# A change to a kernel

A Trainium2 kernel in Tile for eight cores. Each change is traced through the code before it is run; then its result is given, and at the end why.

## The inputs

From the reference program:

~~~python
D_MODEL = 1024
BATCH = 1
SEQ = 512
DEPTH = 2
GRID_W = 64
CTX_LEN = 256
HEAD_DIM = 64
NA_HEADS = 6
NA_WIN_R = 8
NA_WIN_C = 16
SG_GROUPS = 4
SG_CHUNK = 128
GQA_Q_HEADS = 6
GQA_KV_HEADS = 2
Q_BLOCK = 128
ROPE_THETA = 10000.0
D_A = NA_HEADS * HEAD_DIM
D_B = SG_GROUPS * HEAD_DIM
D_C = GQA_Q_HEADS * HEAD_DIM
D_MIX = D_A + D_B + D_C
D_KV_C = GQA_KV_HEADS * HEAD_DIM
IN_SIZES = (D_A, D_A, D_A, 2 * D_B, D_C, D_KV_C, D_KV_C)
D_IN = 3 * D_A + 2 * D_B + D_C + 2 * D_KV_C
D_FF = int(math.ceil(8 * D_MODEL / 3 / 256)) * 256
N_MOD = 6
ALPHA = (2 * DEPTH) ** 0.25
BETA = (8 * DEPTH) ** -0.25
LN_EPS = 1e-6
kernel_name = "hybrid_na_sgmlp_gqa_deepnorm_prefix"
_drawn_inputs = setup_float32
def setup_float32(seed: int = 0) -> dict:
    key = jax.random.key(0)
    ks = jax.random.split(key, 24)
    n = jax.random.normal
    f = jnp.float32
    return {
        "x": n(ks[0], (BATCH, SEQ, D_MODEL), f),
        "c": n(ks[1], (BATCH, D_MODEL), f),
        "ctx": n(ks[2], (BATCH, CTX_LEN, D_MODEL), f),
        "c_ctx": n(ks[3], (D_MODEL,), f),
        "w_mod": n(ks[4], (DEPTH, D_MODEL, N_MOD * D_MODEL), f) * (0.5 * D_MODEL ** -0.5),
        "b_mod": n(ks[5], (DEPTH, N_MOD * D_MODEL), f) * 0.02,
        "w_in": n(ks[6], (DEPTH, D_MODEL, D_IN), f) * D_MODEL ** -0.5,
        "rpb": n(ks[7], (DEPTH, NA_HEADS, 2 * NA_WIN_R - 1, 2 * NA_WIN_C - 1), f) * 0.02,
        "w_s": n(ks[8], (DEPTH, SG_GROUPS, SG_CHUNK, SG_CHUNK), f) * SG_CHUNK ** -0.5,
        "b_s": n(ks[9], (DEPTH, SG_GROUPS, SG_CHUNK), f) * 0.02,
        "g_sgu": 1.0 + 0.02 * n(ks[10], (DEPTH, D_B), f),
        "g_q": 1.0 + 0.02 * n(ks[11], (DEPTH, HEAD_DIM), f),
        "g_k": 1.0 + 0.02 * n(ks[12], (DEPTH, HEAD_DIM), f),
        "g_out": 1.0 + 0.02 * n(ks[13], (DEPTH, D_MIX), f),
        "w_o": n(ks[14], (DEPTH, D_MIX, D_MODEL), f) * (D_MIX ** -0.5 * BETA),
        "ln1_g": 1.0 + 0.02 * n(ks[15], (DEPTH, D_MODEL), f),
        "ln1_b": 0.02 * n(ks[16], (DEPTH, D_MODEL), f),
        "w_ffn_in": n(ks[17], (DEPTH, D_MODEL, 2 * D_FF), f) * D_MODEL ** -0.5,
        "w_ffn_out": n(ks[18], (DEPTH, D_FF, D_MODEL), f) * (D_FF ** -0.5 * BETA),
        "ln2_g": 1.0 + 0.02 * n(ks[19], (DEPTH, D_MODEL), f),
        "ln2_b": 0.02 * n(ks[20], (DEPTH, D_MODEL), f),
    }
def setup_float32(seed=0):
    import zlib
    import numpy as np
    out = dict(_drawn_inputs(seed))
    spreads = {}
    factors = {'b_mod': 3.26, 'rpb': 8.0, 'b_s': 8.0, 'g_sgu': 8.0, 'g_q': 8.0, 'g_k': 8.0, 'g_out': 8.0}
    for name, (base, spread) in spreads.items():
        noise = np.random.default_rng([zlib.crc32(name.encode()), seed]).standard_normal(out[name].shape)
        drawn = base * np.exp(spread * noise) if base else spread * noise
        out[name] = jnp.asarray(drawn.astype(out[name].dtype))
    for name, factor in factors.items():
        out[name] = (out[name] * factor).astype(out[name].dtype)
    return out
def setup_inputs():
    return {k: jnp.asarray(v).astype(jnp.bfloat16) for k, v in setup_float32(0).items()}
~~~

## The kernel

This version passes the check below. Parts that the changes do not touch are left out, as marked.

~~~python
import contextlib
import numpy as np
import concourse.bass as bass
from concourse import mybir
BF = mybir.dt.bfloat16
H = mybir.dt.float16
F32 = mybir.dt.float32
ALU = mybir.AluOpType
ACT = mybir.ActivationFunctionType
AX = mybir.AxisListType
G8 = [list(range(8))]
EPS = 1e-6
# ... lines 13 to 25 left out
def const_tables():
# ... lines 27 to 41 left out
    C = np.zeros((8, 96, 2, 2, 16), np.float32)
    S = np.zeros((8, 96, 2, 2, 16), np.float32)
    C[:, 64:] = 1.0
    C[:, :64, :, 0] = C[:, :64, :, 1] = cos.reshape(8, 64, 2, 16)
    S[:, :64, :, 0] = -sin.reshape(8, 64, 2, 16)
    S[:, :64, :, 1] = sin.reshape(8, 64, 2, 16)
    CS = np.stack([C.reshape(8, 96, 64), S.reshape(8, 96, 64)], 2)
    return J, mask, np.ascontiguousarray(CS)
def kernel(tc, ins, outs):
# ... lines 51 to 53 left out
    V, A, P, D = nc.vector, nc.scalar, nc.gpsimd, nc.sync
# ... lines 55 to 62 left out
    with (
        tc.sbuf_pool(name="cst", bufs=1) as cst,
        tc.sbuf_pool(name="wts", bufs=1) as wts,
        tc.sbuf_pool(name="act", bufs=1) as act,
        tc.sbuf_pool(name="wk", bufs=1) as wk,
        tc.psum_pool(name="psS", bufs=2) as psS,
        tc.psum_pool(name="psB", bufs=4) as psB,
        contextlib.ExitStack() as stack,
        contextlib.ExitStack() as stack2,
    ):
        def bank2(name):
            return psS.tile([128, 2, 512], F32, tag="S", name=name)
        def bank1(name, dt=F32):
            return psB.tile([128, 512 if dt == F32 else 1024], dt, tag="B", name=name)
        stack.enter_context(tc.manual_schedule(engines={mybir.EngineType.PE, mybir.EngineType.SP}))
        def gather(parts, stream=None):
            trig = []
            with tc.collective(replica_groups=G8, shared_outs=[p[0] for p in parts], sems=len(parts),
                               stream=stream) as cc:
                incs = []
                for (dst, src, pat), sem in zip(parts, cc.sems):
                    if pat is None:
                        incs.append(cc.remote_dma_broadcast_einops(dst, src, remote_sem=sem,
                                                                   rearrange="R P S F -> S P R F"))
                    else:
                        incs.append(cc.remote_dma_broadcast_einops(dst, src, remote_sem=sem, repeat=pat))
                    trig.append(cc.last_trigger)
# ... lines 90 to 92 left out
        def after(dma, trig):
            tc.add_manual_dep(dma.ins, trig.ins.name, SYNC, reason="weights stream behind the exchange")
# ... lines 95 to 98 left out
        xtok = act.tile([96, 1024], BF, name="xtok", tag="big", bufs=5)
        D.dma_start(out=xtok[0:64, :], in_=ins["x"][0])
        P.dma_start(out=xtok[64:96, :], in_=ins["ctx"][0])
# ... lines 102 to 104 left out
        def load_wm(l, j):
            t = wts.tile([128, 8, 256], BF, name=f"wm{l}{j}", tag="wm", bufs=2)
# ... lines 107 to 112 left out
        def load_brow(l):
            ds = []
            for j in range(3):
                lj = l * 3 + j
                dst = brow[0][:] if lj == 0 else brow[1][2 * lj - 2:2 * lj, :]
                if lj:
                    ds.append(D.dma_start(out=dst, in_=ins["b_mod"][l, bass.ds(pid * 256 + j * 2048, 256)].rearrange(
# ... lines 120 to 138 left out
        load_rr(0, P, nc.gpsimd.partition_id())
# ... lines 140 to 160 left out
        def warm(bank, n):
            for _ in range(2 * n):
                mm(bank[:, 0:256], lhsT=ident[:], rhs=wz[:], start=True, stop=True)
        th = wk.tile([16, 2, 128], F32, tag="fa", bufs=2, name="th")
# ... lines 165 to 173 left out
        pt = bank1("pt", H)
# ... lines 175 to 178 left out
        def bias_cols(i):
            n = (2, 10)[i]
            pb = bank1(f"pb{i}", BF)
# ... lines 182 to 200 left out
        def mod_blocks(name, blocks, defer=False):
            nb = len(blocks)
            ps = bank1(f"pm{name}")
# ... lines 204 to 210 left out
            for bi, (l, j) in enumerate(blocks):
                c0 = l * 6 + j * 2
                ready = V.tensor_tensor(snd[:, bi * 2:bi * 2 + 2, :], pv[:, bi * 2:bi * 2 + 2, :],
                                bcol[:, c0:c0 + 2].unsqueeze(2).to_broadcast([128, 2, 2]), op=ALU.add)
            rcv = cst.tile([128, 8, nb * 4], F32, name=f"mr{name}")
            tr = gather([(rcv[:], snd[:].rearrange("p a v -> p (a v)"), "R p f -> S p R f")])
            late = lambda: mod_cols(blocks, rcv)
            if defer:
                return (tr, late, ready)
            late()
            return tr
# ... lines 222 to 227 left out
        for d_ in [late_k] + load_win(0, [(768, 1152), (0, 384)]):
            after(d_, ready_a)
        p2 = (pid % 2) * 64
        p4 = (pid % 4) * 32
        def load_small(l):
            ds = []
            ds.append(D.dma_start(out=wsr[0:64, l], in_=ins["w_s"][l, :, bass.ds(p2, 64), :].rearrange("g p q -> p g q")))
            ds.append(D.dma_start(out=wsr[64:96, l],
                                  in_=ins["w_s"][l, :, bass.ds(p4, 32), :].rearrange("g p q -> p g q")))
            with nc.allow_non_contiguous_dma(reason="small bias load"):
                ds.append(D.dma_start(out=bsr[0:64, l], in_=ins["b_s"][l, :, bass.ds(p2, 64)].rearrange("g p -> p g")))
                ds.append(D.dma_start(out=bsr[64:96, l], in_=ins["b_s"][l, :, bass.ds(p4, 32)].rearrange("g p -> p g")))
# ... lines 240 to 243 left out
        def ln_gen(u, n, name, box, bank=None, tg=""):
            sq = wk.tile([128, 8, n], BF, tag=f"sq{n}{tg}", name=f"sq{name}")
            V.tensor_tensor(sq[:], u, u, op=ALU.mult)
            yield
            st = bank(f"st{name}")[:, 0] if bank else bank1(f"st{name}")
# ... lines 249 to 251 left out
            for k in range(8):
                mm(sv[:, 1, :], lhsT=ones[:], rhs=sq[:, k], start=(k == 0), stop=(k == 7))
# ... lines 254 to 266 left out
            box.append(d[:])
# ... lines 268 to 275 left out
        def expand(key, col):
            t = cst.tile([128, 8, 32], H, name=f"ex{key}".replace("(", "").replace(")", "").replace(", ", "_").replace("'", ""),
                         tag=f"ex{key[0]}{key[2]}")
            P.tensor_copy(t[:], col.unsqueeze(2).to_broadcast([128, 8, 32]))
# ... lines 280 to 296 left out
        def step(g):
            return next(g, StopIteration) is not StopIteration
        def fast(g):
            with tc.high_priority():
                return step(g)
        def drain(*gs):
            for g in gs:
                while fast(g):
                    pass
        biasb, wsx, wsc = [], [], []
        def bias_setup(l):
            pr_ = bank1(f"prr{l}", BF)
# ... lines 309 to 313 left out
            biasb.append(bb)
            pbks = []
            for q in range(2):
# ... lines 317 to 321 left out
                pbks.append(pbk)
                yield
            for q, pbk in enumerate(pbks):
                for b in range(2):
                    c0 = q * 32 + b * 16
                    V.tensor_tensor(
                        bb[:].rearrange("p a i c -> p (a i) c")[:, :, c0:c0 + 16],
                        pbk[:, b, 0:384].rearrange("p (c a) -> p a c", a=24),
                        maskt[:, c0:c0 + 16].unsqueeze(1).to_broadcast([128, 24, 16]), op=ALU.add)
                yield
        h = act.tile([128, 8, 96], H, tag="h", bufs=2, name="h0")
        A.activation(bag[:, 2:3], bag[:, 1:2], ACT.Ln, bias=epsc[0:96])
        A.activation(bag[:, 3:4], bag[:, 2:3], ACT.Exp, scale=-0.5)
        xh0 = act.tile([96, 1024], H, tag="big", bufs=5, name="xh0")
        V.tensor_scalar(xh0[:], xtok[:], bag[:, 0:1], bag[:, 3:4], op0=ALU.subtract, op1=ALU.mult)
        pxh = bank1("pxh", H)
        warm(bank1("pwm"), 1)
        for k in range(8):
            tp(pxh[:, k * 96:(k + 1) * 96], xh0[:, k * 128:(k + 1) * 128], identh[0:96, 0:96])
        px = bank1("px", BF)
        for k in range(8):
            tp(px[:, k * 96:(k + 1) * 96], xtok[:, k * 128:(k + 1) * 128], ident[0:96, 0:96])
        xT = act.tile([128, 8, 96], H, tag="xT", bufs=2, name="xT0")
        xhT = wk.tile([128, 8, 96], H, tag="rB", bufs=2, name="xhT0")
        V.tensor_copy(xhT[:].rearrange("p k t -> p (k t)"), pxh[:, 0:768])
        cols_a()
        m0 = modg[0, 0]
        ks = 6
        for k in range(ks, 8):
            for v, (a, b) in enumerate(((0, 64), (64, 96))):
                A.activation(h[:, k, a:b], xhT[:, k, a:b], ACT.Identity, bias=m0[:, 0, v, k:k + 1], scale=m0[:, 1, v, k:k + 1])
        for half, op in ((1, ALU.mult), (0, ALU.add)):
            for v, (a, b) in enumerate(((0, 64), (64, 96))):
                V.tensor_tensor(h[:, 0:ks, a:b], (xhT if half else h)[:, 0:ks, a:b],
                                m0[:, half, v, 0:ks].unsqueeze(2).to_broadcast([128, ks, b - a]), op=op)
        A.copy(xT[:].rearrange("p k t -> p (k t)"), px[:, 0:768])
        ropeC, ropeS = [], []
        def rope_tables(l, e):
            rc = cst.tile([96, 8, 64], F32, name=f"rc{l}")
            rsn = cst.tile([96, 8, 64], F32, name=f"rsn{l}")
            ropeC.append(rc)
            ropeS.append(rsn)
            for i, (a, b) in ((1, (6, 8)), (0, (0, 6))):
                g8 = cst.tile([96, 2, 64], F32, name=f"g8{l}{i}", tag="g8", bufs=2)
                e.tensor_scalar(g8[:, 0, :], gqk[:, i, l, :], 1.0 if i else 0.125, None, op0=ALU.mult)
                gv4 = g8[:].rearrange("p w (a s f) -> p w a s f", a=2, s=2)
                for s in range(2):
                    e.tensor_copy(gv4[:, 1, :, s, :], gv4[:, 0, :, 1 - s, :])
                for t, w in ((rc, 0), (rsn, 1)):
                    e.tensor_tensor(t[:, a:b, :], CSt[:, w, :].unsqueeze(1).to_broadcast([96, b - a, 64]),
                                    g8[:, w, :].unsqueeze(1).to_broadcast([96, b - a, 64]), op=ALU.mult)
                yield
        tabs0 = rope_tables(0, V)
        step(tabs0)
        bdx = act.tile([128, 6, 128], H, name="bdx")
        bdc = act.tile([128, 3, 2, 64], H, name="bdc")
        P.memset(bdx[:], 0.0)
        P.memset(bdc[:], 0.0)
        pc = [act.tile([128, 8, 96], H, name=f"pc{i}") for i in range(3)]
        for t in pc:
            P.memset(t[:], 0.0)
        gk, gvt, z2s, sh = {}, {}, {}, {}
        def drain_ret(g):
            while True:
                try:
                    next(g)
                except StopIteration as e:
                    return e.value
        def project_kv(*a):
            return drain_ret(kv_gen(*a))
        def kv_gen(l, p0, p1, name, gate=None, nw=0):
            w = win[l]
            n = p1 - p0
            pr_ = slice(p0, p1)
            if l not in gk:
                gk[l] = act.tile([128, 8, 4, 96], H, name=f"gk{l}", tag="gk")
                gvt[l] = act.tile([96, 8, 776], H, name=f"gv{l}", tag="gv")
            hh = h[:, :, p0:p1]
            tpos = dict(tile_position=(0, 64)) if p0 else {}
            pkv = bank1(f"pkv{name}")
            warm(pkv, nw)
            for k in range(8):
                mm(pkv[pr_, 0:256], lhsT=hh[:, k, :], rhs=w[:, k, 2048:2304], start=(k == 0), stop=(k == 7), **tpos)
            if p0 == 0:
                sh[l] = (wk.tile([96, 8, 64], H, tag="qr", name=f"qr{name}"),
                         wk.tile([96, 776], H, tag="vs", name=f"vs{name}"))
# ... lines 408 to 427 stand in the diff
                    q5 = qk[pr_, 0:nh * 64].rearrange("p (h a s f) -> p (h a) s f", a=2, s=2, f=16)
                    t5 = t2[pr_, 0:nh * 64].rearrange("p (h a s f) -> p (h a) s f", a=2, s=2, f=16)
                    r5 = ropeS[l][pr_, h0:h1, :].rearrange("p h (a s f) -> p (h a) s f", a=2, s=2)
                    V.tensor_tensor(t5[:, :, s, :], q5[:, :, 1 - s, :], r5[:, :, s, :], op=ALU.mult)
                yield
                V.tensor_tensor(t1[pr_, 0:nh * 64], t1[pr_, 0:nh * 64], t2[pr_, 0:nh * 64], op=ALU.add)
                for a, b, dst in dsts:
                    V.tensor_tensor(dst, t1[pr_, a * 64:b * 64].rearrange("p (h c) -> p h c", c=64),
                                    ss[pr_, a:b].unsqueeze(2).to_broadcast([n, b - a, 64]), op=ALU.mult)
            rope(pkv[pr_, 0:128], 6, 8, [(0, 2, qr[pr_, 6:8, :])])
            kT = wk.tile([128, 4, 96], H, tag=f"kT{p0}", name=f"kT{name}")
            pkz = bank1(f"pk{name}")
            for pr in range(3):
                for k in range(8):
                    mm(pkz[:, pr * n:(pr + 1) * n], lhsT=w[:, k, 384 + pr * 128:384 + (pr + 1) * 128],
                       rhs=hh[:, k, :], start=(k == 0), stop=(k == 7))
            yield
            A.copy(kT[:, 0:3, 0:n], pkz[:, 0:3 * n].rearrange("p (a t) -> p a t", a=3))
            vaug = vs[:, 0:520].rearrange("p (h c) -> p h c", c=65)
            V.memset(vaug[pr_, :, 64:65], 1.0)
            pvv = bank1(f"pvv{name}")
            for k in range(8):
                mm(pvv[pr_, 0:384], lhsT=hh[:, k, :], rhs=w[:, k, 768:1152], start=(k == 0), stop=(k == 7), **tpos)
            A.copy(vaug[pr_, 6:8, 0:64], pkv[pr_, 128:256].rearrange("p (h c) -> p h c", c=64))
            A.copy(vaug[pr_, 0:6, 0:64], pvv[pr_, 0:384].rearrange("p (h c) -> p h c", c=64))
            pkt = bank1(f"pkt{name}", H)
            tp(pkt[:, 0:n], qr[pr_, 6:8, :].rearrange("p a c -> p (a c)"), identh[pr_, pr_])
            V.tensor_copy(kT[:, 3, 0:n], pkt[:, 0:n])
            if n == 96:
                kp = (gk[l][:].rearrange("p r a t -> p r (a t)"), kT[:].rearrange("p a t -> p (a t)"), "R p f -> S p R f")
            else:
                kp = (gk[l][:, :, :, p0:p1], kT[:, :, 0:n], "R p a t -> S p R a t")
            trig = gather([kp, (gvt[l][pr_, :, 0:520], vs[pr_, 0:520], "R p f -> S p R f")], stream="kv")
            if gate:
                gate(trig)
            return qr, rope_gen, vs
        def project_q(l, p0, p1, name, qr, rope):
            project_qa(l, p0, p1, name)
            drain(project_qc(l, p0, p1, name, qr, rope))
        def project_qa(l, p0, p1, name):
            w = win[l]
            n = p1 - p0
            pr_ = slice(p0, p1)
            hh = h[:, :, p0:p1]
            if True:
                pqa = bank1(f"pqa{name}")
                for pr in range(3):
                    for k in range(8):
                        mm(pqa[:, pr * n:(pr + 1) * n], lhsT=w[:, k, pr * 128:(pr + 1) * 128],
                           rhs=hh[:, k, :], start=(k == 0), stop=(k == 7))
                qa3 = pqa[:, 0:3 * n].rearrange("p (a t) -> p a t", a=3)
                for hf in range(2):
                    r = slice(hf * 64, hf * 64 + 64)
                    A.activation(bdx[r, 0:3, hf:128:2], qa3[r, :, 0:64], ACT.Copy, scale=0.125)
                    if n == 96:
                        A.activation(bdc[r, :, 0, hf * 32:hf * 32 + 32], qa3[r, :, 64:96], ACT.Copy, scale=0.125)
        def project_qc(l, p0, p1, name, qr, rope):
            w = win[l]
            pr_ = slice(p0, p1)
            hh = h[:, :, p0:p1]
            if True:
                pqc = bank1(f"pqc{name}")
                for k in range(8):
                    mm(pqc[pr_, 0:384], lhsT=hh[:, k, :], rhs=w[:, k, 1664:2048], start=(k == 0), stop=(k == 7))
                yield from rope(pqc[pr_, 0:384], 0, 6, [(b * 3, b * 3 + 3, qr[pr_, 0:6, :].rearrange("p (a b) c -> p b a c", b=2)[:, b])
                                             for b in range(2)])
        def flip_q(l, p0, p1, name, qr):
            n = p1 - p0
            pr_ = slice(p0, p1)
            if True:
                pqt = bank1(f"pqt{name}", H)
                for i in range(3):
                    tp(pqt[:, i * n:(i + 1) * n], qr[pr_, 2 * i:2 * i + 2, :].rearrange("p a c -> p (a c)"),
                       identh[pr_, pr_])
                q3 = pqt[:, 0:3 * n].rearrange("p (a t) -> p a t", a=3)
                for hf in range(2):
                    r = slice(hf * 64, hf * 64 + 64)
                    V.tensor_copy(bdx[r, 3:6, hf:128:2], q3[r, :, 0:64])
                    if n == 96:
                        V.tensor_copy(bdc[r, :, 1, hf * 32:hf * 32 + 32], q3[r, :, 64:96])
        def project_z(l, p0, p1, name, vs, gate=None):
            w = win[l]
            n = p1 - p0
            pr_ = slice(p0, p1)
            hh = h[:, :, p0:p1]
            if True:
                z = wk.tile([96, 512], F32, tag="z", name=f"z{name}")
                z2 = wk.tile([96, 512], F32, tag="z2", name=f"z2{name}")
                z2s[l] = z2
                for a, b in ((256, 512), (0, 256)):
                    pz = bank1(f"pz{name}{a}")
                    for k in range(8):
                        mm(pz[pr_, a:b], lhsT=hh[:, k, :], rhs=w[:, k, 1152 + a:1152 + b], start=(k == 0), stop=(k == 7))
                    zz, z2z = z[pr_, a:b], z2[pr_, a:b]
                    A.copy(zz, pz[pr_, a:b])
                    A.activation(z2z, pz[pr_, a:b], ACT.Square)
                    yield
                    V.tensor_scalar(z2z, z2z, 0.044715, 1.0, op0=ALU.mult, op1=ALU.add)
                    V.tensor_tensor(z2z, z2z, zz, op=ALU.mult)
                    V.tensor_scalar(z2z, z2z, -25.0, None, op0=ALU.max)
                    yield
                    sigmoid(z2z, z2z, z2z, scale=1.5957691216057308)
                    yield
                    V.tensor_tensor(z2z, z2z, zz, op=ALU.mult)
                    if a:
                        bs_ = wk.tile([96, 6], F32, tag="bst", name=f"bst{name}")
                        V.bn_stats(bs_[pr_], z2z)
                        bg = wk.tile([96, 4], F32, tag="bag", name=f"bag{name}")
                        V.bn_aggr(bg[pr_, 0:2], bs_[pr_])
                        yield
                        A.activation(bg[pr_, 2:3], bg[pr_, 1:2], ACT.Ln, bias=epsc[pr_])
                        A.activation(bg[pr_, 3:4], bg[pr_, 2:3], ACT.Exp, scale=-0.5)
                        yield
                        vn = wk.tile([96, 256], H, tag="vn", name=f"vn{name}")
                        V.tensor_scalar(vn[pr_], z2z, bg[pr_, 0:1], bg[pr_, 3:4], op0=ALU.subtract, op1=ALU.mult)
                        V.tensor_tensor(vs[pr_, 520:776], vn[pr_], gsg[pr_, l, :], op=ALU.mult)
                        tr_s = gather([(gvt[l][pr_, :, 520:776], vs[pr_, 520:776], "R p f -> S p R f")], stream="sg")
                        if gate:
                            gate(tr_s)
                        yield
# ... lines 548 to 552 left out
        def load_ffn(l):
# ... lines 554 to 557 left out
            ds.append(D.dma_start(out=wfo[l][:, 0:2, :],
                                  in_=ins["w_ffn_out"][l, 0:256, :].rearrange("(k p) n -> p k n", p=128)))
            ds.append(D.dma_start(out=wfo[l][0:96, 2, :], in_=ins["w_ffn_out"][l, 256:352, :]))
            return ds
        def gate0(trig):
            ds = load_win(0, [(1664, 2048), (1408, 1664)])
            ds.append(D.dma_start(out=gsg[:], in_=ins["g_sgu"][:, :].unsqueeze(0).broadcast_to([96, NL, 256])))
            ds += load_win(0, [(1152, 1408)])
            ds += load_brow(0) + load_brow(1) + [load_wm(0, 1), load_wm(0, 2)] + load_vrow() + load_small(0)
            for d_ in ds:
                after(d_, trig[0])
        def gate_s(trig):
            global_tr.append(trig)
        global_tr = []
        vcol = cst.tile([128, 5, NL, 8], F32, name="vcol")
        def cols():
            pvv_ = bank1("pvv_", BF)
            tp(pvv_[:, 0:80], vrow[:], ident[0:80, 0:80])
            V.tensor_copy(vcol[:].rearrange("p a l k -> p (a l k)"), pvv_[:, 0:80])
        def spat_setup(l):
            wx = cst.tile([64, 2, 4, 64], BF, name=f"wsx{l}", tag="wsx")
            pwx = bank1(f"pwx{l}")
            pw = pwx[0:64, 0:512].rearrange("q (h g p) -> q h g p", h=2, g=4)
            for hf in range(2):
                for g in range(4):
                    mm(pw[:, hf, g, :], lhsT=wsr[0:64, l, g, hf * 64:hf * 64 + 64], rhs=ident[0:64, 0:64],
                       start=True, stop=True)
            (V.tensor_copy if l else A.copy)(wx[:], pw)
            wsx.append(wx)
            if l == 0:
                wc = cst.tile([96, 4, 4, 32], BF, name=f"wsc{l}")
                pwc = bank1(f"pwc{l}")
                pw = pwc[64:96, 0:512].rearrange("q (h g p) -> q h g p", h=4, g=4)
                for qd in range(4):
                    for g in range(4):
                        mm(pw[:, qd, g, :], lhsT=wsr[64:96, l, g, qd * 32:qd * 32 + 32], rhs=ident[64:96, 64:96],
                           start=True, stop=True, tile_position=(64, 64))
                V.tensor_copy(wc[64:96], pw)
                wsc.append(wc)
        B0 = bias_setup(0)
        pj0 = project_kv(0, 0, 96, "j0", gate0, 4)
        drain(B0)
        project_qa(0, 0, 96, "j0")
        step(tabs0)
        z0 = project_z(0, 0, 96, "j0", pj0[2], gate_s)
        q0 = project_qc(0, 0, 96, "j0", pj0[0], pj0[1])
        def pv_(ob, PT, q0, qs, hd, u, l, tpos):
            vc0 = hd * 65 if u < 3 else 390 + (hd - 6) // 3 * 65
            for r in range(8):
                mm(ob, lhsT=PT[:, r, q0:q0 + qs[0]:qs[1]] if qs[1] > 1 else PT[:, r, q0:q0 + qs[0]],
# ... lines 608 to 610 left out
        def finish_gen(on, O, rows, c0, name):
            n = rows.stop - rows.start
            rden = wk.tile([96, 6], F32, tag="rden", bufs=2, name=f"rden{name}")
            Ov = O[rows, 0:390].rearrange("p (h c) -> p h c", c=65)
            V.reciprocal(rden[rows], Ov[:, :, 64])
            V.tensor_tensor(on[rows, c0:c0 + 384].rearrange("p (h c) -> p h c", c=64), Ov[:, :, 0:64],
                            rden[rows].unsqueeze(2).to_broadcast([n, 6, 64]), op=ALU.mult)
            yield
            yield from group_norm_gen(on, rows, c0, 384, name)
# ... lines 620 to 625 left out
        def group_norm_gen(on, rows, c0, width, name):
            junk = wk.tile([96, 384], BF, tag="junk", name=f"junk{name}")
            ssq = wk.tile([96, 2], F32, tag="ssq", bufs=2, name=f"ssq{name}")
            A.activation(junk[rows, 0:width], on[rows, c0:c0 + width], ACT.Square, accum_out=ssq[rows, 0:1])
# ... lines 630 to 632 left out
            V.tensor_scalar(on[rows, c0:c0 + width], on[rows, c0:c0 + width], ssq[rows, 1:2], None, op0=ALU.mult)
        def attention_x(l, on, plan, nwarm=4):
# ... lines 635 to 637 left out
            def scores(u):
                ks = u if u < 3 else 3
                S = bank2(f"S{l}{u}")
                if u == 0:
                    warm(S[:, 0], nwarm)
# ... lines 643 to 649 left out
            def rowmax(u):
                mx = wk.tile([128, 1], F32, tag="mx", bufs=4, name=f"mx{l}{u}")
                V.tensor_reduce(mx[:], Ss[u][:, :, 0:384], axis=AX.XY, op=ALU.max, negate=True)
                mxs[u] = mx
            def expo(u):
                Pms[u] = wk.tile([128, 8, 96], H, tag="Pm", bufs=2, name=f"Pm{l}{u}")
                S, mx = Ss[u], mxs[u]
                A.activation(Pms[u][:].rearrange("p (b r) c -> p b (r c)", b=2), S[:, :, 0:384], ACT.Exp, bias=mx[:])
            def flip(u):
                pT = bank1(f"pT{l}{u}", H)
# ... lines 660 to 662 left out
            def unload(u, on_dve):
                PTs[u] = wk.tile([96, 8, 128], H, tag="PT", bufs=2, name=f"PT{l}{u}")
                (V.tensor_copy if on_dve else A.copy)(PTs[u][:].rearrange("p r q -> p (r q)"), pTs[u][0:96, :])
            def values(u):
                if u % 3 == 0:
                    Os[u // 3] = bank1(f"O{l}{u}")
# ... lines 669 to 673 left out
            for op in plan:
                if not isinstance(op, str):
                    op()
                elif op[0] == "C":
                    unload(int(op[1]), op[2] == "d")
                elif op[0] == "W":
                    nwb[0] += 1
                    warm(bank1(f"wb{l}{nwb[0]}"), int(op[1]))
                elif op[0] == "N":
                    step(fin[int(op[1])])
                else:
                    dict(S=scores, M=rowmax, E=expo, F=flip, V=values)[op[0]](int(op[1]))
        def attention_c(l, on):
# ... lines 687 to 689 left out
            def scores(gi):
                S = bank2(f"Sc{l}{gi}")[:, 0]
# ... lines 692 to 695 left out
                mx = wk.tile([128, 1], F32, tag="mx", bufs=4, name=f"mxc{l}{gi}")
                V.tensor_reduce(mx[:], S[:, 0:256], axis=AX.X, op=ALU.max, negate=True)
                A.activation(pc[gi][:, :, 64:96], S[:, 0:256].rearrange("p (r c) -> p r c", c=32), ACT.Exp, bias=mx[:])
            def flip(gi):
# ... lines 700 to 702 left out
                PTs[gi] = wk.tile([96, 8, 128], H, tag="rB", bufs=2, name=f"PTc{l}{gi}")
# ... lines 704 to 736 left out
        def spatial(l, on, rows):
# ... lines 738 to 740 left out
            pmx = bank1(f"pmx{l}{rows.start}")
# ... lines 742 to 760 left out
        def merge_gen(l, on, rows, xin, dst, box, name, nw=0):
            n = rows.stop - rows.start
            v = rows.start // 64
            poT = bank1(f"poT{name}", H) if v == 0 else psS.tile([128, 2, 1024], H, tag="S", name=f"poT{name}")[:, 0]
            oT = wk.tile([128, 8, 64], H, tag="oT", name=f"oT{name}")
            if v == 0:
                py = [bank1(f"py{name}{b}") for b in range(2)]
# ... lines 768 to 770 left out
            wb = bank2(f"warm{name}")[:, 0] if nw else None
            for ka, kb in ((0, 5), (5, 8)) if v else ((0, 3), (3, 5), (5, 8)):
                for k in range(ka, kb):
                    if k == 3 and v == 0:
                        warm(bank1(f"wo{name}"), 3)
# ... lines 776 to 783 left out
            warm(wb, nw // 2)
            h2 = act.tile([128, 2, 8, 32], H, tag="h2", bufs=2, name=f"h2{name}")
            np_ = n // 32
            def half(i):
# ... lines 788 to 792 left out
                t = act.tile([128, 8, 8, 32], H, tag="big", bufs=5, name=f"hall{name}{i}")
                box.append((t, gather([(t[:].rearrange("p r k t -> p r (k t)"), h2[:, i].rearrange("p k t -> p (k t)"),
                                        "R p f -> S p R f")], stream=f"h{i}")))
            subs = [half(i) for i in range(np_)]
            while subs:
                for g in list(subs):
                    if step(g):
                        warm(wb, nw // 2)
# ... lines 801 to 803 left out
            if v == 0:
                warm(wb if nw else bank1(f"wm{name}"), 9 if nw else 5)
        yrs, tr_y = {}, {}
        def ffn_in(l, hall, f, gT, name):
            m = FT[f]
            ab = bank1(f"ab{name}{f}")
# ... lines 810 to 813 left out
            ac = wk.tile([128, 256], F32, tag="fa", bufs=2, name=f"fa{name}{f}")
            V.tensor_scalar(ac[0:m], ab[0:m, 0:256], -40.0, None, op0=ALU.max)
            sg = wk.tile([128, 256], F32, tag="fs", bufs=2, name=f"fs{name}{f}")
# ... lines 817 to 819 left out
        def ffn_out(l, gT, name):
            ys = act.tile([128, 8, 8, 32], H, tag="big", bufs=5, name=f"ys{name}")
            for d2 in range(4):
                py = bank1(f"pf{name}{d2}")
# ... lines 824 to 829 left out
                src = py[:].rearrange("p (d s t) -> p s d t", d=2, s=8)
                (A.copy if d2 % 2 else V.tensor_copy)(ys[:, :, d2 * 2:d2 * 2 + 2, :], src)
                if d2 == 1:
                    yield
            yr = act.tile([128, 8, 256], H, tag="big", bufs=5, name=f"yr{name}")
            tr_y[name] = gather([(yr[:], ys[:].rearrange("p s d t -> p s (d t)"), None)], stream="y")
            yrs[name] = yr
        def ffn_plan(l, srcs, plan):
            gTs, outs_ = {}, {}
            for op in plan:
                if not isinstance(op, str):
                    op() if callable(op) else step(op)
                elif op[0] == "o":
                    if op[1] not in outs_:
                        outs_[op[1]] = ffn_out(l, gTs[op[1]], f"{op[1]}{l}")
                    step(outs_[op[1]])
                else:
                    if op[1] == "0":
                        gTs[op[0]] = wk.tile([128, 3, 256], BF, tag="gT", bufs=2, name=f"gT{op[0]}{l}")
                    ffn_in(l, srcs[op[0]](), int(op[1]), gTs[op[0]], f"{op[0]}{l}")
        def post_gen(l, i, dst, x1, name, hdst=None):
            sl = slice(i * 32, i * 32 + 32)
            ps = bank1(f"ysum{name}")
            for r in range(8):
                mm(ps[:, 0:256], lhsT=identh[:], rhs=yrs[name][:, r, :], start=(r == 0), stop=(r == 7))
            yv = [(0, 8, ps[:, 0:256].rearrange("p (k t) -> p k t", k=8))]
            yield from twonorm_gen(dst[:, :, sl], x1[:, :, sl], yv, mcol(l, 5, i // 2, 32), 32, 3, l,
                                   ("m1", l + 1, i // 2), ("m0", l + 1, i // 2),
                                   hdst[:, :, sl] if hdst is not None else None, f"q{name}")
        XR, CR = slice(0, 64), slice(64, 96)
        ons = act.tile([96, 1024], H, name="ons", tag="ons")
        mods_b_cols = None
        def mods_b():
            bias_cols(1)
            nonlocal mods_b_cols
            tr, mods_b_cols, _ = mod_blocks("b", [(0, 1), (0, 2)], True)
            ds = load_wo(0) + load_ffn(0) + load_small(1) + load_rr(1) + [load_wm(1, 0), load_wm(1, 1)]
            for d_ in ds:
                after(d_, global_tr[0][0])
        def late_setup():
            cols()
            spat_setup(0)
        stack2.close()
        Q, Z = lambda: step(q0), lambda: step(z0)
        attention_x(0, ons, [
            "S0", "M0", "E0", "S1", "M1", "E1", "W4", "F0", "C0d", "S2", "M2", "E2", "F1", "C1a", "W1", "V0", Q, Z, "W1",
            "F2", "C2d", "V1", Q, Z, Z, Q, "W2", Z, Z, Z, "V2", "W1", lambda: flip_q(0, 0, 96, "j0", pj0[0]), mods_b, "W3",
            "S3", "M3", "E3", "S4", "M4", "E4", Z, "N2", "N2", "N2", "W1", "F3", "C3a", "S5", "M5", "E5", Z, "W1", "V3", "F4",
            "C4d", Z, "W2", "V4", Z, late_setup, "F5", "C5a", lambda: spat_in(0, XR), "W1", "V5",
            lambda: spatial(0, ons, XR), "N5", "N5", "N5"])
        mods_b_cols()
        expand_ln(0, 0)
        expand_mod(0, 4, 3, 0)
        expand_mod(0, 4, 3, 1)
        expand_ln(0, 1)
        x1 = act.tile([128, 8, 96], H, tag="x1", name="x10")
        hx, hc = [], []
        def chain_x():
            yield from merge_gen(0, ons, XR, xT[:, :, XR], x1[:, :, XR], hx, "x0")
        def chain_c():
            yield from attention_c(0, ons)
            spatial(0, ons, CR)
            yield
            yield from merge_gen(0, ons, CR, xT[:, :, CR], x1[:, :, CR], hc, "c0")
        X, C = chain_x(), chain_c()
        nx = 0
        while fast(X):
            nx += 1
            if nx < 4 or nx % 2 == 0:
                step(C)
        for d_ in load_win(1, [(384, 768), (2048, 2304), (768, 1152), (0, 384), (1664, 2048), (1152, 1664)]):
            after(d_, hx[1][1][0])
        xN = act.tile([128, 8, 96], H, tag="xT", bufs=2, name="xT1")
        h1 = act.tile([128, 8, 96], H, tag="h", bufs=2, name="h1")
        def mods_c():
            mod_blocks("c", [(1, 0), (1, 1)])
            expand_mod(1, 1, 0, 0)
            expand_mod(1, 1, 0, 1)
            after(load_wm(1, 2), hx[1][1][0])
        def late_wo():
# ... lines 910 to 950 stand in the diff
        x2 = act.tile([128, 8, 96], H, tag="x1", name="x11")
        hx = []
        drain(merge_gen(1, on2, XR, xN[:, :, XR], x2[:, :, XR], hx, "x1o", 4))
        allw = wts.tile([128, 8, 2304], BF, name="allw", tag="win")
        xF = act.tile([128, 8, 64], H, tag="xT", bufs=2, name="xF")
        def final(i, nm):
            sl = slice(i * 32, i * 32 + 32)
            yield from post_gen(1, i, xF, x2, nm)
            yield
            pf = bank1(f"pfin{i}", H)
            for k in range(8):
                tp(pf[0:32, k * 128:(k + 1) * 128], xF[:, k, sl], identh[:])
            fin = act.tile([32, 1024], BF, name=f"fin{i}", tag="big", bufs=5)
            V.tensor_copy(fin[:], pf[0:32, :])
            allx = allw[0:32, :, i * 1024:(i + 1) * 1024]
            gather([(allx, fin[:], "R p f -> S p R f")], stream="o")
            D.dma_start(out=out[0].rearrange("(r i p) d -> i p r d", p=32, i=2)[i], in_=allx)
# ... lines 968 to 971 stand in the diff
~~~

## The check

Each version is built for the chip and then run in the instruction-level simulator with its race detector on. The run must end, and the outputs must be finite and agree with the reference within bounds. A version can fail by a data race, a semaphore race, a deadlock, NaN or inf, wrong values, a read of memory that it has not written, or a refusal by the build. The simulator fills memory that was never written with NaN and refuses most reads of bytes that still belong to an earlier tile. Tile gives a tile its slot at its first write; tiles of one tag take their slots in the order in which the code first writes them, while other ready work may be reordered; a deadlock over slots is found when the kernel is built.

## Change 1, to the kernel above

~~~diff
--- before.py
+++ after.py
@@ -408,20 +408,21 @@
             qr, vs = sh[l]
             def rope(src, h0, h1, dsts):
                 drain(rope_gen(src, h0, h1, dsts))
+            sfx = "c" if p0 else ""
             def rope_gen(src, h0, h1, dsts):
                 nh = h1 - h0
-                qk = wk.tile([96, 384], F32, tag="rB", bufs=2, name=f"qk{name}{h0}")
+                qk = wk.tile([96, 384 if p0 == 0 else 128], F32, tag="rB" + sfx, bufs=2, name=f"qk{name}{h0}")
                 A.copy(qk[pr_, 0:nh * 64], src)
-                sq = wk.tile([96, 384], F32, tag="rB", bufs=2, name=f"qsq{name}{h0}")
+                sq = wk.tile([96, 384 if p0 == 0 else 128], F32, tag="rB" + sfx, bufs=2, name=f"qsq{name}{h0}")
                 A.activation(sq[pr_, 0:nh * 64], src, ACT.Square)
-                ss = wk.tile([96, 8], F32, tag="qss", name=f"qss{name}{h0}")
+                ss = wk.tile([96, 8], F32, tag="qss" + sfx, name=f"qss{name}{h0}")
                 V.tensor_reduce(ss[pr_, 0:nh], sq[pr_, 0:nh * 64].rearrange("p (h c) -> p h c", c=64), axis=AX.X,
                                 op=ALU.add)
                 yield
                 A.activation(ss[pr_, 0:nh], ss[pr_, 0:nh], ACT.Ln, scale=1.0 / 64, bias=epsc[pr_])
                 A.activation(ss[pr_, 0:nh], ss[pr_, 0:nh], ACT.Exp, scale=-0.5)
-                t1 = wk.tile([96, 384], F32, tag="rA", bufs=2, name=f"t1{name}{h0}")
-                t2 = wk.tile([96, 384], F32, tag="rA", bufs=2, name=f"t2{name}{h0}")
+                t1 = wk.tile([96, 384 if p0 == 0 else 128], F32, tag="rA" + sfx, bufs=2, name=f"t1{name}{h0}")
+                t2 = wk.tile([96, 384 if p0 == 0 else 128], F32, tag="rA" + sfx, bufs=2, name=f"t2{name}{h0}")
                 V.tensor_tensor(t1[pr_, 0:nh * 64], qk[pr_, 0:nh * 64],
                                 ropeC[l][pr_, h0:h1, :].rearrange("p h c -> p (h c)"), op=ALU.mult)
                 for s in range(2):
@@ -910,41 +911,49 @@
             wo1 = load_wo(1)
             after(wo1[0], hc[0][1][0])
             after(wo1[1], hc[0][1][0])
+        FC = lambda: fast(C)
         bs1 = bias_setup(1)
         Pa, Pb = post_gen(0, 0, xN, x1, "a0", h1), post_gen(0, 1, xN, x1, "b0", h1)
         ffn_plan(0, dict(a=lambda: hx[0][0], b=lambda: hx[1][0], c=lambda: hc[0][0]), [
-            C, "a0", C, "a1", "a2", C, lambda: drain(rope_tables(1, P)), "b0", C, "b1", C, "oa", mods_c, C, "b2", C, "oa",
-            lambda: drain(C), "ob", "ob", late_wo, bs1, bs1, bs1, lambda: spat_setup(1), "c0", Pa, "c1", Pa,
+            C, "a0", C, "a1", "a2", FC, lambda: drain(rope_tables(1, P)), "b0", FC, "b1", FC, "oa", mods_c, FC, "b2", FC,
+            "oa", lambda: drain(C), "ob", "ob", late_wo, Pa, lambda: warm(bank1("wfc"), 3), "c0", "c1", Pa,
             lambda: mod_blocks("d", [(1, 2)]), "c2", Pb, Pa, lambda: drain(Pa), "oc", Pb, "oc"])
         for d_ in load_ffn(1):
             after(d_, tr_y["c0"][0])
         h = h1
         Pc = post_gen(0, 2, xN, x1, "c0", h1)
         kv_done = []
-        fast(Pb)
-        drain(Pb, bs1)
-        kvx = kv_gen(1, 0, 64, "x1", None, 2)
+        Pc = post_gen(0, 2, xN, x1, "c0", h1)
+        kv_done = []
+        drain(Pb)
+        h = h1
+        warm(bank1("wq0"), 2)
+        fast(Pc)
+        warm(bank1("wq1"), 2)
+        fast(Pc)
+        kvx = kv_gen(1, 0, 64, "x1", None)
         step(kvx)
+        pjx = drain_ret(kvx)
+        step(bs1)
+        project_qa(1, 0, 64, "x1")
+        q1 = project_qc(1, 0, 64, "x1", pjx[0], pjx[1])
+        z1 = project_z(1, 0, 64, "x1", pjx[2], lambda tr: after(tr[0], kv_done[0][1]))
         fast(Pc)
-        pjx = drain_ret(kvx)
-        fast(Pc)
-        project_qa(1, 0, 64, "x1")
-        warm(bank1("wq1"), 5)
-        fast(Pc)
-        warm(bank1("wq2"), 5)
+        step(q1)
+        drain(bs1)
+        spat_setup(1)
+        step(z1)
         drain(Pc)
         with tc.high_priority(), tc.manual_schedule(engines={mybir.EngineType.DVE, mybir.EngineType.Activation}):
-            project_kv(1, 64, 96, "c1", kv_done.append, 1)
+            project_kv(1, 64, 96, "c1", kv_done.append, 2)
         expand_ln(1, 0)
         expand_mod(1, 4, 3, 0)
         expand_ln(1, 1)
-        q1 = project_qc(1, 0, 64, "x1", pjx[0], pjx[1])
-        z1 = project_z(1, 0, 64, "x1", pjx[2], lambda tr: after(tr[0], kv_done[0][1]))
         on2 = act.tile([96, 1024], H, name="on2", tag="ons")
         Q, Z = lambda: step(q1), lambda: step(z1)
         with tc.manual_schedule(engines={mybir.EngineType.DVE, mybir.EngineType.Activation}):
             attention_x(1, on2, [
-                Q, Q, "S0", "M0", Q, "S1", "E0", Z, "M1", lambda: flip_q(1, 0, 64, "x1", pjx[0]), Z, "E1", "F0", "C0d", "S2",
+                Q, "S0", "M0", Q, "S1", "E0", "M1", lambda: flip_q(1, 0, 64, "x1", pjx[0]), Z, "E1", "F0", "C0d", "S2",
                 "F1", Z, "M2", "C1a", "V0", Z, "E2", "S3", "F2", "M3", Z, "C2d", "V1", "E3", Z, "S4", "V2", "N2", "M4", "F3",
                 "C3a", "N2", "E4", "S5", "N2", Z, "F4", "M5", "C4d", Z, "V3", "E5", Z, "F5", "V4", Z, "C5a",
                 lambda: spat_in(1, XR), "V5", "N5", lambda: spatial(1, on2, XR), "N5", "N5"])
@@ -968,4 +977,11 @@
         Pa = final(0, "a1")
         ffn_plan(1, dict(a=lambda: hx[0][0], b=lambda: hx[1][0]), [
             "a0", "a1", "a2", "b0", "b1", "oa", "b2", "oa", "ob", "ob"])
-        drain(Pa, final(1, "b1"))
+        Pb = final(1, "b1")
+        fast(Pa)
+        fast(Pa)
+        warm(bank1("wf1"), 4)
+        fast(Pb)
+        drain(Pa)
+        warm(bank1("wf2"), 2)
+        drain(Pb)
~~~

### Trace

1. Hunks in order.
 - `rope_gen`: a new closure name `sfx` ("c" when `p0` is non-zero). Tags `rB`, `qss`, `rA` become `rBc`, `qssc`, `rAc` for the 64:96 rows, and widths shrink from 384 to 128 there.
 - Layer-0 `ffn_plan`: some `C` become `FC = lambda: fast(C)`. The three `bs1` steps and `spat_setup(1)` leave the plan, `Pa` moves ahead of "c0", and a `warm` on a new bank `wfc` joins.
 - The middle: `Pc` and `kv_done` are defined twice, `h = h1` twice; banks `wq0`, `wq1`; `kv_gen(1, 0, 64)` without warm; `bs1`, `project_qa`, `q1`, `z1`, `spat_setup(1)` reordered; `project_kv(1, 64, 96, ...)` with warm 2.
 - `attention_x(1)` plan: one `Q` and one `Z` fewer at the head, and one `Q` fewer overall.
 - End: `final(1, "b1")` stepped by `fast` between warms on `wf1`, `wf2`.

2. Width 128 in `rope_gen` when `p0 = 64`. The only call there is `rope(pkv[pr_, 0:128], 6, 8, ...)`, so `nh = 2` and `nh * 64 = 128`. Every access is `[pr_, 0:128]`, exactly the tile. For `project_qc` with `p0 = 0`, `nh = 6` and width is 384. Could the generator returned from the 64:96 call be used with six heads? `project_kv(1, 64, 96, ...)` discards its return value, so no.

3. Closure binding of `sfx`. `rope` calls `rope_gen` only after `sfx` is assigned on the preceding line, and `p0` is a parameter per call. `pjx[1]` carries `sfx = ""`, so `q1` uses `rA`, `rB`, `qss`. Bound correctly.

4. Space. New tags: `rBc` 2 × 128 × 4 = 1024 bytes, `rAc` 1024, `qssc` 32 (padded small). Growth is about 2 KiB per partition. The total cannot be formed, because the weight and table tiles are partly omitted; nothing printed shows fullness.

5. Slots of `rB`, 2 bufs, shared by `qk`, `sq`, `xhT0` and `PTc`. `qk` and `sq` of `q1` then stay live until the attention plan's `Q`. Meanwhile `project_kv(1, 64, 96)` runs its rope. Under old tags its `qk` would wait for `q1`'s `qk`, whose reader comes later in the code: a cycle. The new `rBc` and `qssc` tags close that. Does anything else between use `rB` or `qss`? `expand_*`, `spat_setup`, `bias_setup` printed lines do not; the omitted lines of `twonorm_gen` and `bias_setup` are unseen.

6. Does `project_kv` touch other single-slot tags whose holder `q1` or `z1` still needs? `qr` and `vs` are allocated only at `p0 == 0`; `kT{p0}` is separate (`kT0`, `kT64`). `sh[1]` was set by `kvx`, so `qr, vs = sh[l]` resolves. Row 64:96 of `qr` and `vs` is fresh; `qr[pr_, 6:8]`, `vaug[pr_, ...]` are written before `tp` and `gather` read them.

7. PSUM tag `B`, 4 slots, first writes in code order. Follow the held banks. `kvx` first step: `pkvx1` and `pkx1` (written), yield. `pjx`: `pvvx1`, `pktx1`; all their readers are inside the generator. `step(bs1)`: the generator's first trip allocates `prr1`, then `yield`. `project_qa`: `pqax1`, read at once. `fast(Pc)`: third step of `Pc`. `step(q1)`: `pqcx1` is read by `A.copy` and `ACT.Square` before the first yield, so it is released. `drain(bs1)`: both `pbk` banks are taken, and both are read. At most two pbk banks are held. No later write needs a slot whose release lies after it.

8. What does `Pc` hold? `post_gen` takes `ysum` from `B`, then `twonorm_gen` (omitted) works from it, and may hold banks across yields. Held banks in the worst printed window: `ysum` or statistics of `Pc`, with `pqa` and others rotating. The bodies of `twonorm_gen` and `ln_gen` show one stats bank `st`. Even two held by `Pc` would leave a slot for `pqa`, which is released by its own activations. If `pbk` banks come as `psS` the pressure is lower: `pbk[:, b, 0:384]` is three-dimensional, the shape of `bank2`, tag `S`. So `bs1` holds `S`, with 2 slots, both of them across the third yield.

9. Question: between `step(bs1)` and `drain(bs1)`, does anything need tag `S`? No `pbk` is held. `poT` with `v = 1` belongs to `chain_c`, drained earlier inside the plan. `Pa`, `Pb` have finished. `warm` calls use `bank1`. Nothing waits on a slot, and `drain(bs1)` takes q = 0 and q = 1 into the two slots, then reads both. This closes.

10. Does anything use `biasb[1]` or `wsx[1]` before they exist? `biasb.append(bb)` happens in `drain(bs1)`, and `attention_x(1)` follows it. `spat_setup(1)` stands before `attention_x(1)`; its `wsx` tag is one buffer, and layer 0's readers (`spatial(0, ...)`) precede it in the code. `wsr[0:64, 1]` comes from `load_small(1)`. `bs1` order relative to `load_rr(1)` is later than before, which is safe.

11. `h`. `h = h1` appears before `kv_gen`; `kv_gen` reads `hh = h[:, :, 0:64]` when first stepped, after `drain(Pa)` in the plan and `drain(Pb)` wrote columns 0:64 of `h1`. `project_kv(1, 64, 96)` follows `drain(Pc)`, which writes 64:96. `z1`'s and `q1`'s generators read `h` at first `next`, still `h1`, columns 0:64. The duplicated `Pc` is an unstarted generator, replaced without having issued an instruction; `kv_done` is rebound before any lambda uses it.

12. `z1`'s gate lambda is `after(tr[0], kv_done[0][1])`: evaluated at the "sg" gather. Where is that? `step(z1)` once runs to the first yield (after `z`, `z2` square). The gate sits after four more yields within the a = 256 trip, so at the sixth `Z`. `project_kv` appends to `kv_done` in between. The list holds two triggers, so index 1 exists. Is the count of `Z` right? For each z half: yields after square, after max, after sigmoid; a = 256 adds after bag, after exp, after gather. That is 6 + 3 (plus an unseen tail). The old plan has 9 `Z`: two at the head, then seven more.

13. Recount the new plan: `Z` after `flip_q`, after "F1", after "V0", after "M3", after "E3", after the last "N2", after "C4d", after "E5", after "V4": nine. The old list had one `Z` before `flip_q` as well, hence ten. The new total is nine plus the preliminary `step(z1)`, ten again. Correction to step 12: the old count is ten, and it is unchanged.

14. `Q`: old three, new two plus `step(q1)`. `rope_gen` yields twice, so the third step ends it. The second `Q` precedes `flip_q`, so `qr[:, 0:6]` is complete. `bdx[.., 0:3]` comes from `project_qa`, before "S0". The `flip_q` part `bdx[.., 3:6]` serves units 3 to 5, first used at "S3", after it.

15. Slots of `z`, `z2`, one buffer each: `z1`'s first write waits for layer 0's reader in `spatial(0)`; all earlier, including `spatial(0, ons, CR)` in `C`, drained. The CR user is complete.

16. Manual ordering of DVE and Activation around `project_kv`: under `manual_schedule` those engines issue in code order. PE and SP are manual throughout. `step(z1)` leaves `pz` read by Activation before its yield, so no bank is left for later. `project_kv` needs `pkvc1`, `pkc1`, `pvvc1`, `pktc1`: four banks of `B`, with `pkv` read by `A.copy(vaug[pr_, 6:8])` after `pvv` is written, so at most three held, `pkt` fourth. All older tiles are already finished in code, so the four fit.

17. Plan of `ffn`: `Pa` now precedes "c0", after "ob", "ob", when `yrs["a0"]` exists (the name is "a0" in `ffn_out`). `Pa` has five steps, then drain; `ab` takes one `B` slot, `wfc` one transient. `Pa` was already interleaved with "c0". `mod_blocks("d")` writes `modg[1, 2]`, needed by LN2 gates of layer 1 only. `Pa`'s use of `m1`,`m0` of layer 1 comes from `mods_c`.

18. End: `final` steps. `Pa` twice, `wf1`, `Pb` once, `drain(Pa)`, `wf2`, `drain(Pb)`. Both generators may hold `ysum` and a statistics bank: up to two each, plus `pfin0` when `Pa` drains while `Pb` holds one or two. `Pa`'s banks end before `pfin0`. `fin` tags `big`, 5 slots: `hall` ×2, `ys`/`yr` ×2; old code had the same tags in the same order. `final(1, "b1")` creation issues nothing before its first step, and `yrs["b1"]` exists then.

19. Weighing. The riskiest access is the 64:96 rope while `q1` is half done; the suffix tags close it. Remaining risk lies in unseen `twonorm_gen` bank and work-tile tags shared by `Pc` and `Pa`/`Pb`, and in slot order at the end. The forecast is a pass.

Verdict before the run: it passes the check (chance of passing: 69 in 100).

### Result

The version passed the check.

## Why change 1 passed

A near version deadlocked:

~~~text
concourse.bass_interp.DeadlockException: Deadlock detected!
Tile qsqc16_2577 (needed by I-2578, InstActivation from kernel.py::416) is waiting for a slot of tag 'rB' of pool 'wk' (bufs=2); all of that tag's slots are held by qkc16_2575, qkx10_2459.
If the tiles on a line above must be live at the same time, raise bufs= for their tag or give some of them another tag.
Core 0, ins I-2580, InstTensorReduce from kernel.py::418 deadlocked waiting for instruction I-2578, InstActivation from kernel.py::416 to complete in instruction I-2580
[cut]
~~~

From that version to this one:

~~~diff
--- before.py
+++ after.py
@@ -409,11 +409,12 @@
             def rope(src, h0, h1, dsts):
                 drain(rope_gen(src, h0, h1, dsts))
+            sfx = "c" if p0 else ""
             def rope_gen(src, h0, h1, dsts):
                 nh = h1 - h0
-                qk = wk.tile([96, 384], F32, tag="rB", bufs=2, name=f"qk{name}{h0}")
+                qk = wk.tile([96, 384 if p0 == 0 else 128], F32, tag="rB" + sfx, bufs=2, name=f"qk{name}{h0}")
                 A.copy(qk[pr_, 0:nh * 64], src)
-                sq = wk.tile([96, 384], F32, tag="rB", bufs=2, name=f"qsq{name}{h0}")
+                sq = wk.tile([96, 384 if p0 == 0 else 128], F32, tag="rB" + sfx, bufs=2, name=f"qsq{name}{h0}")
                 A.activation(sq[pr_, 0:nh * 64], src, ACT.Square)
-                ss = wk.tile([96, 8], F32, tag="qss", name=f"qss{name}{h0}")
+                ss = wk.tile([96, 8], F32, tag="qss" + sfx, name=f"qss{name}{h0}")
                 V.tensor_reduce(ss[pr_, 0:nh], sq[pr_, 0:nh * 64].rearrange("p (h c) -> p h c", c=64), axis=AX.X,
                                 op=ALU.add)
@@ -421,6 +422,6 @@
                 A.activation(ss[pr_, 0:nh], ss[pr_, 0:nh], ACT.Ln, scale=1.0 / 64, bias=epsc[pr_])
                 A.activation(ss[pr_, 0:nh], ss[pr_, 0:nh], ACT.Exp, scale=-0.5)
-                t1 = wk.tile([96, 384], F32, tag="rA", bufs=2, name=f"t1{name}{h0}")
-                t2 = wk.tile([96, 384], F32, tag="rA", bufs=2, name=f"t2{name}{h0}")
+                t1 = wk.tile([96, 384 if p0 == 0 else 128], F32, tag="rA" + sfx, bufs=2, name=f"t1{name}{h0}")
+                t2 = wk.tile([96, 384 if p0 == 0 else 128], F32, tag="rA" + sfx, bufs=2, name=f"t2{name}{h0}")
                 V.tensor_tensor(t1[pr_, 0:nh * 64], qk[pr_, 0:nh * 64],
                                 ropeC[l][pr_, h0:h1, :].rearrange("p h c -> p (h c)"), op=ALU.mult)
~~~

The easiest place to break is the rope of `project_kv(1, 64, 96, "c1", ...)`, which now runs while `q1` is half done. `step(q1)` stops at the first `yield` of `rope_gen`. By then the square tile of `q1` has been read by `V.tensor_reduce`, so its slot can be freed, but `qk` is still needed by the `V.tensor_tensor` lines after the yield, and `ss` by the final scaling.

Those readers are issued only by the `Q` entries of the `attention_x(1, ...)` plan, later in the code.

With the shared tag `rB` and `bufs=2`, the 64:96 `qk` takes the freed slot and `sq` finds none. The near version's message says exactly this: `qsqc16_2577` waits while `qkc16_2575` and `qkx10_2459` hold the slots, and the reduction I-2580 waits for I-2578. The release of `qkx10` stands behind that reduction.

`tag="rB" + sfx`, with `sfx = "c" if p0 else ""`, gives the 64:96 rows their own two slots. `"qss" + sfx` matters as well, since `qss` has one slot held by `q1`; a stall there is likely but was not run. The deciding rule, that a slot is freed only after its tile's last use, here a read, fits the holders that the message names.

On a chip. No chip run of this version is shown, and a pass in the simulator leaves that open.

The trace in hindsight. The forecast was right. Step 5 decided it, by the real cause, with two false details. "`qk` and `sq` of `q1` then stay live": only `qk` does; the last reader of `sq` stands before the yield. "its `qk` would wait": `qkc16` got a slot, and `qsqc16` waited.

Step 12, "at the sixth `Z`": the sixth step of `z1` is the plan's fifth `Z`, since `step(z1)` is the first. Its "The old plan has 9 `Z`" is ten, as step 13 corrects.

Step 17, "`Pa` has five steps, then drain": the new plan has three. Its "needed by LN2 gates of layer 1 only" is too narrow: `expand_mod(1, 4, 3, 0)` reads `modg[1, 2]` as well.

Steps 8, 9, 17 and 18 rested on left-out lines: the `pbk` tag was guessed from its shape, and the banks of `twonorm_gen` were unseen. Step 8's "The bodies of `twonorm_gen` and `ln_gen` show one stats bank `st`" is false for `twonorm_gen`, whose body is not printed. The pass settles that those orders end without deadlock in this check.

To carry over. When a generator is started early and left at a yield, list the tiles still to be read after that yield, and check that whatever runs before its next step does not need their slots in the same tag, above all where engines keep code order.
